# A change to a kernel

A Trainium2 kernel in raw Bass. Each change is traced through the code before it is run; then its result is given, and at the end why.

## The inputs

From the reference program:

~~~python
D_MODEL = 1024
BATCH = 1
SEQ = 512
DEPTH = 2
D_FF = 2816
N_SUB = 3
W_A = D_MODEL // 2
W_B = D_MODEL // 2
H_A = 8
DH_A = W_A // H_A
G_B = 8
DG_B = W_B // G_B
CONV_A = 4
CONV_B = 31
LRU_C = 8.0
W_C = D_MODEL
H_C = 8
DH_C = W_C // H_C
CHUNK = 128
EPS = 1e-6
_first_inputs = first_inputs
_narrow_inputs = first_inputs
GRID_W = 64
CTX_LEN = 256
N_EVEN = (DEPTH + 1) // 2
N_ODD = DEPTH // 2
RWKV_HEAD = 64
RWKV_HEADS = (3 * D_MODEL // 4) // RWKV_HEAD
RWKV_W = RWKV_HEADS * RWKV_HEAD
LORA_W = 64
LORA_A = 64
FOUR_GROUPS = 4
FOUR_W = D_MODEL - RWKV_W
FOUR_GROUP_W = FOUR_W // FOUR_GROUPS
MIX_W = RWKV_W + FOUR_W
N_SHIFT = 3 * RWKV_W + 2 * LORA_W + 2 * LORA_A
EVEN_IN = N_SHIFT + RWKV_W + 2 * FOUR_W
RWKV_GN_EPS = 64e-5
RET_HEADS = 8
RET_HEAD = D_MODEL // RET_HEADS
RET_W = RET_HEADS * RET_HEAD
ODD_IN = 4 * RET_W
RET_CHUNK = 128
ROPE_BASE = 10000.0
_drawn_inputs = setup_inputs
def setup_inputs(seed=0):
    out = dict(first_inputs(seed))
    for name, value in second_inputs(seed + 1).items():
        if name != "x":
            out[name + "_2"] = value
    return out
def setup_inputs(seed=0):
    import zlib
    import numpy as np
    out = dict(_drawn_inputs(seed))
    spreads = {}
    factors = {'ev_w2_2': 7.648,
     'ev_a2_2': 4.03,
     'ev_r_k_2': 3.781,
     'ev_lnx_g_2': 11.574,
     'ev_lnx_b_2': 28.88,
     'norm_post_2': 2.675}
    for name, (base, spread) in spreads.items():
        noise = np.random.default_rng([zlib.crc32(name.encode()), seed]).standard_normal(out[name].shape)
        drawn = base * np.exp(spread * noise) if base else spread * noise
        out[name] = __import__('jax').numpy.asarray(drawn.astype(out[name].dtype))
    for name, factor in factors.items():
        out[name] = (out[name] * factor).astype(out[name].dtype)
    return out
~~~

## The kernel

This version passes the check below. Parts that the changes do not touch are left out, as marked.

~~~python
from contextlib import ExitStack, contextmanager
import numpy as np
import concourse.bass as bass
from concourse import mybir
F32 = mybir.dt.float32
F32R = mybir.dt.float32r
ALU = mybir.AluOpType
ACT = mybir.ActivationFunctionType
AX = mybir.AxisListType
P = 128
D = 1024
DB = D // P
# ... lines 13 to 24 left out
DECAY = float(np.exp(-0.5))
CH = 128
RAW = 4
SPLIT = 2
ADA = 2
ADA_W = 256
FIRST_ADA = 8
# ... lines 32 to 38 left out
def loop(eng, lo, hi, step, body):
    turns = (hi - lo) // step
    if turns >= 2:
        with eng.Fori(0, turns) as t:
            for u in range(step):
                body(t * step + (lo + u), lo + u)
        lo += turns * step
    for i in range(lo, hi):
        body(i, i)
# ... lines 48 to 70 left out
for _page, _rows in enumerate(PARAM_PAGES):
# ... lines 72 to 80 left out
def constants():
    i = np.arange(P)
    c = np.zeros((P, CONST_W), np.float32)
    c[:, 0:128] = np.eye(P)
    c[:, 128:256] = 1.0
    c[:, 256:384] = (i[:, None] // 64) == (i[None, :] // 64)
    c[:, 384:388] = (i[:, None] % 4) == np.arange(4)[None, :]
    c[:, 388:390] = (i[:, None] % 2) == np.arange(2)[None, :]
# ... lines 89 to 91 left out
    c[:, 393:425] = (i[:, None] // 64) == (np.arange(32)[None, :] // 16)
    su = (i[:, None] < i[None, :]).astype(np.float32)
    iu = (i[:, None] <= i[None, :]).astype(np.float32)
    masks = np.stack([su, iu, su.T, iu.T]).astype(np.float32)
    levels = []
    for n in (1, 2, 4, 8, 16, 32, 64):
        same = (i[:, None] // (2 * n)) == (i[None, :] // (2 * n))
        m = same & ((i[:, None] // n) % 2 == 1) & ((i[None, :] // n) % 2 == 0)
        levels += [m, m.T]
    levels = np.stack(levels).astype(np.float32)
    strict = -np.tril(np.ones((32, 32), np.float32), -1)
    strict = np.ascontiguousarray(np.broadcast_to(strict.reshape(1, -1), (96, 1024)))
    dist = np.abs(i[:, None] - i[None, :]).astype(np.float32)
    def dft(n):
        a = 2 * np.pi * np.outer(np.arange(n), np.arange(n)) / n
        return np.cos(a), np.sin(a)
    c64, s64 = dft(64)
    feat = np.zeros((P, 256))
# ... lines 110 to 113 left out
    for n in (CTX, SEQ):
        cn, sn = dft(n)
        time.append((np.stack([cn, -sn]) / np.sqrt(n * 64.0)).astype(np.float32))
    half = 64
    tok = np.arange(SEQ)
    rc = np.stack([tok // GRID, tok % GRID], -1).astype(np.float32)
    inv = (np.float32(10000.0) ** (-np.arange(0, half, 2, dtype=np.float32) / half)).astype(np.float32)
    ang = (rc[:, :, None] * inv).astype(np.float32).reshape(SEQ, half).T
    cos, sin = np.cos(ang), np.sin(ang)
    rope = np.stack([np.concatenate([cos, cos]), np.concatenate([-sin, sin])]).astype(np.float32)
    posrow = np.stack([np.broadcast_to(i + 1.0, (P, P)), np.broadcast_to(P - i + 0.0, (P, P))])
    return {
        "const": c, "masks": masks, "levels": levels, "dist": dist, "strict": strict,
        "dft_feat": feat.astype(np.float32), "dft_ctx": time[0], "dft_lat": time[1],
        "rope": rope, "posrow": posrow.astype(np.float32),
    }
class Weights:
    def __init__(self):
        self.phases, self.total = [], 0
    def add(self, *segments):
        phase, n = [], self.total
        ada_before = sum(s.ada_n for p in self.phases for s in p)
        for turns, sources, ada, *count in segments:
            ada_n = (count[0] if count else turns) if ada else 0
            phase.append(Names(n=turns, sources=sources, per=len(sources), base=n,
                                         ada=ada, ada_n=ada_n, ada_base=FIRST_ADA + ada_before))
            n += turns * len(sources)
            ada_before += ada_n
        self.total = n
        self.phases.append(phase)
        return phase
def load_ada(sp, K, seg, i, s):
    m, slot = seg.ada_base + i, (seg.ada_base + s - FIRST_ADA) % ADA
    if seg.ada_base + s >= FIRST_ADA + ADA:
        sp.wait_ge(K.ada_used, m - (ADA - 1))
    sp.dma_start(K.ada_raw[:, slot], seg.ada(i)).then_inc(K.ada_landed[slot], 16)
def load_turn(sp, K, seg, i, s):
    for j, source in enumerate(seg.sources):
        n, first = seg.base + seg.per * i + j, seg.base + seg.per * s + j
        if first >= RAW:
            sp.wait_ge(K.lo_ready, n - (RAW - 1))
# ... lines 155 to 168 stand in the diff
        def turn(i, s, seg=seg):
            load_turn(sp, K, seg, i, s)
            if s < seg.ada_n:
                load_ada(sp, K, seg, i, s)
        if 0 < seg.ada_n < seg.n:
# ... lines 174 to 180 stand in the diff
    first = (seg.base + seg.per * s + j) // RAW + 1
    if isinstance(i, int):
        return 16 * first
    return (seg.base + seg.per * i + j - (seg.base + seg.per * s + j) % RAW) * (16 // RAW) + 16
def split_hi(act, K, seg, i, s, j, tiles):
    n, first = seg.base + seg.per * i + j, seg.base + seg.per * s + j
    act.wait_ge(K.landed[first % RAW], landed_value(seg, i, s, j))
    if first >= SPLIT:
        act.wait_ge(K.chunks_done, n - (SPLIT - 1))
    act.activation(K.w_hi[:, first % SPLIT, 0:tiles, :], K.raw[:, first % RAW, 0:tiles, :],
                   ACT.Copy).then_inc(K.hi_ready, 1)
def split_lo(pool, K, seg, i, s, j, tiles):
    n, first = seg.base + seg.per * i + j, seg.base + seg.per * s + j
    pool.wait_ge(K.hi_ready, n + 1)
    pool.tensor_tensor(K.w_lo[:, first % SPLIT, 0:tiles, :], K.raw[:, first % RAW, 0:tiles, :],
                       K.w_hi[:, first % SPLIT, 0:tiles, :].bitcast(F32),
                       ALU.subtract).then_inc(K.lo_ready, 1)
def split_next(eng, K, index, split):
    split(eng, K, K.weights.phases[index + 1][0], 0, 0, 0, 8)
def split_second(act, K, index):
    seg = K.weights.phases[index + 1][0]
    split_hi(act, K, seg, 0 if seg.per > 1 else 1, 0 if seg.per > 1 else 1, 1 if seg.per > 1 else 0, 8)
def early_weights(S, region, first):
    tiles = [region[:, q:q + 2, :].rearrange("p a (t c) -> p (a t) c", c=P) for q in range(first, first + 8, 2)]
    S.early = {2: tiles[0:2], 3: tiles[2:4]}
def early_hi(act, K, S, base, c):
    n = base + c
    act.wait_ge(K.landed[n % RAW], 16 * (n // RAW + 1))
    act.activation(S.early[c][HI], K.raw[:, n % RAW], ACT.Copy).then_inc(K.hi_ready, 1)
def early_lo(pool, K, S, base, c):
    n = base + c
    pool.wait_ge(K.hi_ready, n + 1)
    pool.tensor_tensor(S.early[c][LO], K.raw[:, n % RAW], S.early[c][HI].bitcast(F32), ALU.subtract).then_inc(K.lo_ready, 1)
def split_all(pool, K, phase, tiles, ahead=0):
    for g, (seg, counts) in enumerate(zip(phase, tiles)):
        step = RAW // int(np.gcd(RAW, seg.per))
        def body(i, s, seg=seg, counts=counts):
            for j in range(seg.per):
                if g or seg.per * s + j >= ahead:
                    split_lo(pool, K, seg, i, s, j, counts[j])
        lead = step if g == 0 and ahead else 0
        for i in range(lead):
            body(i, i)
        loop(pool, lead, seg.n, step, body)
def multiply(pe, K, seg, i, s, j, tiles, outs, moving, first=True, last=True, before=None):
    n, slot = seg.base + seg.per * i + j, (seg.base + seg.per * s + j) % SPLIT
    pe.wait_ge(K.lo_ready, n + 1)
    for k in range(tiles):
        if before:
            before(k)
        for p, (wp, ap) in enumerate(PASSES):
# ... lines 232 to 237 left out
def multiply_first(pe, K, S, n, outs, moving):
    chunks = [(K.w_hi[:, n % SPLIT], K.w_lo[:, n % SPLIT]), (K.w_hi[:, (n + 1) % SPLIT], K.w_lo[:, (n + 1) % SPLIT]),
              S.early[2]]
    for k in range(DB):
        pe.wait_ge(S.h_ready, k + 1)
        for c, w in enumerate(chunks):
            if k == 0:
                pe.wait_ge(K.lo_ready, n + c + 1)
            for p, (wp, ap) in enumerate(PASSES):
# ... lines 247 to 250 left out
def multiply_fourth(pe, K, S, n, out, moving):
    pe.wait_ge(K.lo_ready, n + 4)
    for k in range(DB):
        for p, (wp, ap) in enumerate(PASSES):
# ... lines 255 to 257 left out
def multiply_two(pe, K, n, outs, moving, before):
    lag = 2
    for k in range(DB + lag):
        for c, kc in ((0, k), (1, k - lag)):
# ... lines 262 to 267 left out
            for p, (wp, ap) in enumerate(PASSES):
# ... lines 269 to 273 left out
def multiply_last_apart(pe, K, n, outs, moving, before):
    def products(c, k):
        for p, (wp, ap) in enumerate(PASSES):
# ... lines 277 to 306 left out
def norm_pe(pe, N, K, banks, width, carried=False):
# ... lines 308 to 320 left out
def norm_dve(dve, N, K, banks, width, carried=False):
# ... lines 322 to 333 left out
def pre_act(act, K, S, mods, carried=False):
# ... lines 335 to 344 left out
def pre_dve(dve, K, S, mods, gain, banks, carried=False):
    width = width_of(mods)
    for n, (_, _, scale, _) in enumerate(mods):
# ... lines 348 to 360 left out
    for b in range(DB):
        if b >= 2:
            dve.wait_ge(S.h_ready, b - 1)
        for n, (sl, x, _, _) in enumerate(mods):
# ... lines 365 to 379 left out
def post_dve(dve, K, S, mods, gain, res, banks, after_pre=True, pre_count=None, before=None):
    width = width_of(mods)
    for n, (_, _, gate) in enumerate(mods):
# ... lines 383 to 386 left out
    for n, _ in enumerate(mods):
# ... lines 388 to 395 left out
    for b in range(DB):
        if b >= 2:
            dve.wait_ge((S.x_even, S.x_odd)[b % 2], b // 2)
        for n, (sl, _, _) in enumerate(mods):
# ... lines 400 to 407 left out
def post_pool(pool, K, S, mods, after_pre=True):
# ... lines 409 to 436 left out
def sums_pe(pe, K, out, src, start, stop, weights=None):
    weights = weights if weights is not None else K.ones[:, 0:32]
    for c in range(4):
        mm = pe.matmul(out[32 * c:32 * c + 32, 0:P], weights, src[:, c * P:(c + 1) * P], start=start, stop=stop)
# ... lines 441 to 461 left out
def quick_pre_act(act, K, S, base, shift, update=True):
# ... lines 463 to 474 left out
def quick_pre_dve(dve, K, S, shift, update=True):
# ... lines 476 to 516 left out
def quick_pre_pool(pool, K, S, base, update=True):
# ... lines 518 to 552 left out
def border_dve(dve, K, S, index, gate, gain, res, bank_of, bank, before=None):
# ... lines 554 to 611 left out
def quick_post_dve(dve, K, S, gate, gain, res, before=None):
# ... lines 613 to 677 left out
def wide_post_dve(dve, K, S, gates, gain, banks):
    for n, gate in enumerate(gates):
# ... lines 680 to 731 left out
def phase(K, *names, split=True):
    nc = K.nc
    with ExitStack() as ctx:
        S = Names()
        assert len(set(names)) == len(names) <= K.local_n, len(names)
        for k, name in enumerate(names):
# ... lines 738 to 744 left out
        S.sb = lambda name, shape, dt=F32: K.sbuf(ctx, name, shape, dt)
        S.psum = lambda name, shape, dt=F32: K.psum(ctx, name, shape, dt)
# ... lines 747 to 751 left out
    K.local0, K.other0 = K.other0, K.local0
def norm_names(group):
    return tuple(f"{group}.{n}" for n in NORM_SEMS)
def ada_sum(dve, K, steps, m, vecs, raw, part, acc):
    for k in range(DB):
        for v, vec in enumerate(vecs):
# ... lines 758 to 763 left out
            if v == len(vecs) - 1 and k == DB - 1:
# ... lines 765 to 769 left out
def ada_pe(pe, K, m, nv, acc, cols):
    pe.wait_ge(K.ada_used, m + 1)
    for v in range(nv):
        for half in range(2):
            mm = pe.matmul(cols[:, 2 * v + half:2 * v + half + 1], acc[:, v, half * P:(half + 1) * P], K.ones[:, 0:1],
                           start=True, stop=True)
    mm.then_inc(K.ada_total, 1)
# ... lines 777 to 783 left out
def ada_chunk(dve, K, S, seg, i, s, base):
    steps, source, m = Steps(dve, S.steps, base), seg.ada, seg.ada_base + i
    n, slot = m - FIRST_ADA, (seg.ada_base + s - FIRST_ADA) % ADA
    dve.wait_ge(K.ada_landed[slot], (n - slot) * (16 // ADA) + 16)
    ada_sum(dve, K, steps, m, source.use, K.ada_raw[:, slot], S.ada_part, K.ada_acc)
    def finish():
        ada_columns(dve, K, steps, m, source.bias(i), source.out(i), source.vecs, S.ada_cols)
        assert steps.n == ada_ops(source.vecs)
    return finish
def start_phase(K):
    nc, A = K.nc, K.A
    u0 = K.weights.phases[0][0]
    with phase(K, "const_in", "x_in", "turned", "copied", "x_turned", "x_copied", "silu_ready", "steps",
               "root_inv", "x_summed", "root_ready", *(f"first_landed{i}" for i in range(FIRST_ADA)), split=False) as S:
        S.rows_in = (K.pool_sem("rows_in0"), K.pool_sem("rows_in1"))
        xin = S.sb("x_in", [P, SEQ // P, D])
        first_raw = S.sb("first_ada", [P, FIRST_ADA, DB, ADA_W])
# ... lines 801 to 803 left out
        S.y = K.z
# ... lines 805 to 808 left out
        part = S.psum("ada_part", [P, 2, ADA_W])
        cols = [S.psum(f"ada_cols{i}", [P, 512]) for i in range(2)]
        col_of = lambda m: cols[m // (FIRST_ADA - 1)][:, 2 * m:2 * m + 2]
        acc = S.sb("first_sums", [P, FIRST_ADA, ADA_W])
        sums = K.sums
        with nc.Block() as block:
            @block.sync
            def _(sp):
                sp.dma_start(K.const[:], A["const"]).then_inc(S.const_in, 16)
                for m in range(FIRST_ADA):
                    sp.dma_start(first_raw[:, m], K.ada_src(0, m)).then_inc(first_landed[m], 16)
                load_ahead(sp, K, K.weights.phases[0])
            @block.scalar
            def _(act):
                act.dma_start(xin[:], A["x"].rearrange("a (t p) d -> p (a t) d", p=P)).then_inc(S.x_in, 16)
                act.wait_ge(S.copied, 2)
                for v, name in enumerate(("c", "c_2")):
# ... lines 826 to 838 left out
            def _(pool):
                for page, entries in enumerate(PARAM_PAGES):
# ... lines 841 to 850 left out
            def _(pe):
# ... lines 852 to 874 left out
                for m in range(FIRST_ADA):
                    ada_pe(pe, K, m, 1, acc[:, m:m + 1], col_of(m))
            @block.vector
            def _(dve):
# ... lines 879 to 889 left out
                for m in range(FIRST_ADA):
# ... lines 891 to 893 left out
                    if m == FIRST_ADA - 1:
# ... lines 895 to 900 left out
                dve.wait_ge(K.ada_total, FIRST_ADA - 1)
                for m in range(FIRST_ADA):
# ... lines 903 to 920 left out
def ffn_phase(K, index, layer, sub, which, carry=True):
    nc, A = K.nc, K.A
    seg = K.weights.phases[index]
    up, down = seg[:-1], seg[-1]
# ... lines 925 to 927 left out
    with phase(K, *norm_names("post"), *SUB_SEMS, *BORDER_SEMS, "silu_ready", "prod_ready",
               "hid_hi", "hid_ready", "steps", "lam_z", split=False) as S:
        S.ada_part = S.psum("ada_part", [P, 2, ADA_W])
        S.ada_cols = K.sums
        S.tp = [S.psum(f"scaled{i}", [P, 512]) for i in range(2)]
# ... lines 933 to 935 left out
        K.sq = S.sb("sq", [P, 2, SEQ])
        K.ssq = S.sb("ssq", [P, SEQ])
        S.h, S.y = K.h_first, K.z
        S.ssqz, S.cross = prod[:, 0, :], prod[:, 1, :]
        banks = [S.psum(f"acc{i}", [P, 512]) for i in range(3)] + [K.spare]
        down_bank = lambda n: banks[n % 4][:]
        S.side = S.ada_part.rearrange("p a b -> p (a b)")
        early_weights(S, hid[:, LO], FB - 8)
        update = index > 0
        with nc.Block() as block:
# ... lines 946 to 949 left out
            def _(pool):
                split_lo(pool, K, u0, 0, 0, 1, 8)
                quick_pre_pool(pool, K, S, u0.base, update)
                split_all(pool, K, [Names(n=FB, per=2, base=u0.base), down], [(8, 8), tiles], 4)
# ... lines 954 to 958 left out
            def _(act):
# ... lines 960 to 970 left out
                def turn(i, s):
                    if s:
                        split_up(i + 1, s + 1)
                    hidden(i, s)
                turn(0, 0)
                turn(1, 1)
                loop(act, 2, FB - 1, 2, turn)
# ... lines 978 to 991 left out
                        act.wait_ge(S.lam_z, 1)
                        act.activation(K.lam[:, 1], K.lam[:, 1], ACT.Exp, scale=-1.0).then_inc(S.lam_z, 1)
                if carry:
                    split_next(act, K, index, split_hi)
                act.wait_ge(K.chunks_done, down.base + 3 * DB)
                if carry:
                    border_act_last(act, K, S, down_bank(DB - 1))
                    split_second(act, K, index)
                else:
                    quick_post_act(act, K, S, down_bank(DB - 1))
            @block.tensor
            def _(pe):
                done = 0
                if update:
                    quick_pre_pe(pe, K, S, banks[1])
                for part in up:
                    def turn(i, s, part=part, done=done):
                        i, s = i + done, s + done
                        if s >= 2:
                            pe.wait_ge(S.prod_ready, i - 1)
                        hm = lambda p, k, sl: S.h[:, p, k, sl]
                        if s == 0:
                            multiply_first(pe, K, S, u0.base, [bank[:] for bank in banks[0:3]], hm)
                        elif s == 1:
                            multiply_fourth(pe, K, S, u0.base, banks[3][:], hm)
# ... lines 1017 to 1027 stand in the diff
                    done += part.n
                pe.wait_ge(S.prod_ready, FB - 1)
                def block_turn(n, s):
                    if s >= 4:
                        pe.wait_ge(S.post.sq_ready, n - 3)
                    for j in range(3):
                        if s == 0:
                            pe.wait_ge(S.hid_ready, (8, 16, FB)[j])
                        multiply(pe, K, down, n, s, j, tiles[j], [(banks[s % 4][:], LAT)],
                                 lambda p, k, sl, j=j: hid[:, p, 8 * j + k, sl], first=j == 0, last=j == 2)
                    if s < down.ada_n:
                        ada_pe(pe, K, down.ada_base + n, down.ada.vecs, K.ada_acc, S.ada_cols)
                for n in range(4):
                    block_turn(n, n)
                loop(pe, 4, DB, 4, block_turn)
                if carry:
                    border_pe(pe, K, S, banks[0], banks[1])
                else:
                    quick_post_pe(pe, K, S)
            @block.vector
            def _(dve):
                quick_pre_dve(dve, K, S, shift, update)
                done, base = 0, 0
                for part in up:
                    nv = part.ada.vecs if part.ada else 0
                    per = ada_ops(nv) if nv else 0
                    def turn(i, s, part=part, done=done, base=base, nv=nv, per=per):
                        if nv:
                            finish = ada_chunk(dve, K, S, part, i, s, i * per + base)
                        i, s = i + done, s + done
                        dve.wait_ge(S.silu_ready, i + 1)
                        dve.wait_ge(K.chunks_done, u0.base + 2 * i + 2)
                        dve.tensor_tensor(prod[:, s % 2, :], sil[:, s % 2, :], banks[2 * (s % 2) + 1][:],
                                          ALU.mult).then_inc(S.prod_ready, 1)
                        dve.wait_ge(S.hid_hi, i + 1)
                        dve.tensor_tensor(hid[:, LO, at(i, 1), :], prod[:, s % 2, :],
                                          hid[:, HI, at(i, 1), :].bitcast(F32),
                                          ALU.subtract).then_inc(S.hid_ready, 1)
                        if nv:
                            finish()
                    loop(dve, 0, part.n, 2, turn)
                    done += part.n
                    base += part.n * per
                def chunk(n):
                    if n < down.ada_n:
                        ada_chunk(dve, K, S, down, n, n, base + n * ada_ops(down.ada.vecs))()
                    elif index == 0 and n == down.ada_n:
                        lam = K.lam
                        steps = Steps(dve, S.steps, base + n * ada_ops(down.ada.vecs))
# ... lines 1077 to 1091 left out
def out_pe(pe, K, S, seg, operand, banks_of, ready, done=0):
    for n in range(done, DB):
# ... lines 1094 to 1097 left out
def out_act(act, K, S, seg, banks_of, width, first_split, quick=None):
# ... lines 1099 to 1113 left out
def mixer_ab_phase(K, index, layer, sub):
    nc, A = K.nc, K.A
    first_seg, out_seg = K.weights.phases[index][0], K.weights.phases[index][-1]
    in_seg = Names(n=16, per=1, base=first_seg.base)
    shift, scale, gate = (K.mod_cols(layer, sub, kind) for kind in range(3))
    HB = 4
    order = [("value", 0), ("gate", 0), ("value", 1), ("gate", 1), ("ax", 0), ("ax", 1), ("ax", 2), ("ax", 3),
             ("value", 3), ("gate", 3), ("value", 2), ("gate", 2), ("ag", 0), ("ag", 1), ("ag", 2), ("ag", 3)]
    v_order = [0, 1, 3, 2]
    with phase(K, *norm_names("post"), "scaled", "h_hi", "h_ready", "fac_ready", *BORDER_SEMS, "gate_ready", "v_ready", "ax_ready", "ag_ready",
# ... lines 1124 to 1126 left out
        K.sq = S.sb("sq", [P, 2, SEQ])
        K.ssq = S.sb("ssq", [P, SEQ])
# ... lines 1129 to 1140 left out
        S.h, ri, th, mf = K.h_first, K.r_i, K.tanh, K.m_full
        S.ssqz, S.cross = xc[:, 2, :], xc[:, 3, :]
        banks = [S.psum(f"acc{i}", [P, 512]) for i in range(3)] + [K.spare]
        S.tp = [S.psum(f"scaled{i}", [P, 512]) for i in range(2)]
# ... lines 1145 to 1149 left out
        S.side = stat[:]
# ... lines 1151 to 1153 left out
        with nc.Block() as block:
# ... lines 1155 to 1167 left out
            def _(act):
# ... lines 1169 to 1187 left out
                for n, (kind, i) in enumerate(order):
# ... lines 1189 to 1217 left out
                for b in range(HB):
                    for g, name in enumerate(("gate_br", "gate_bi")):
# ... lines 1220 to 1342 left out
            def _(dve):
# ... lines 1344 to 1347 left out
                done = 0
# ... lines 1349 to 1354 left out
                def conv_b(b, done, beside={}):
                    dve.wait_ge(S.v_ready, v_order.index(b) + 1)
                    for k in range(CONV_B):
# ... lines 1358 to 1360 left out
                        if k >= 2:
                            dve.wait_ge(S.conv_b, done - 1)
                            ins = dve.scalar_tensor_tensor(vc[:, b, :] if k == CONV_B - 2 else acc, src, col, acc,
                                                           ALU.mult, ALU.add)
                        else:
                            if done:
                                dve.wait_ge(S.conv_b, done)
# ... lines 1368 to 1370 left out
                        done += 1
                        if k in beside:
                            beside[k]()
                    dve.wait_ge(S.conv_b, done)
                    dve.tensor_tensor(vc[:, b, :], S.tp[0][:], vc[:, b, :], ALU.add).then_inc(S.conv_b, 1)
                    return done + 1
# ... lines 1377 to 1390 left out
                done = conv_b(0, done, {8: lambda: gated(1)})
                done = conv_b(1, done)
                gated(2)
                deviation(0)
                dve.wait_ge(S.conv_b, done)
# ... lines 1396 to 1416 left out
                done = conv_b(2, done)
                dve.wait_ge(S.conv_b, done)
# ... lines 1419 to 1453 left out
def mixer_c_phase(K, index, layer, sub):
    nc, A = K.nc, K.A
    values, gates, out_seg = K.weights.phases[index]
    in_seg = Names(n=2 * DB, per=1, base=values.base)
    shift, scale, gate = (K.mod_cols(layer, sub, kind) for kind in range(3))
    NC = SEQ // CH
    with phase(K, *norm_names("post"), "scaled", "h_hi", "h_ready", "fac_ready", *BORDER_SEMS, "z_ready", "mean_ps", "mean", "mean_spread",
               "dev_ready", "dev_sq", "var_ps", "std", "inv", "inv_spread", "vn_scaled", "vn_ready", "vt_ps", "vt_ready",
               "ws_ps", "ws_ready", "mix_ps", "m_full", "m_hi", "m_ready", split=False) as S:
        K.sq = S.sb("sq", [P, 2, SEQ])
        K.ssq = S.sb("ssq", [P, SEQ])
        S.ws_in, S.mask_in = K.pool_sem("ws_in"), K.pool_sem("mask_in")
# ... lines 1466 to 1472 left out
        S.h = K.h_first
        S.ssqz, S.cross = mf[:, 0, :], mf[:, 1, :]
# ... lines 1475 to 1479 left out
        S.tp = [S.psum(f"scaled{i}", [P, 512]) for i in range(2)]
        bank_of = lambda n: banks[n % 4] if n < DB else banks[n % 2]
        turn = lambda b: banks[2 + b % 2]
        mixp = S.tp
        S.side = stat[:]
# ... lines 1485 to 1656 left out
def output_phase(K):
    nc = K.nc
    with phase(K, "turned", "copied", "stored") as S:
# ... lines 1660 to 1702 left out
def even_in_phase(K, index, layer):
    nc, A, u = K.nc, K.A, K.u
    seg, four, gate_r, gate_f = K.weights.phases[index]
    late = [(four, 0, LATE_FOUR), (four, 1, LATE_FOUR + 1), (gate_r, 0, 0), (gate_r, 1, 1), (gate_f, 0, LATE_GATE_F)]
    following = K.weights.phases[index + 1][0]
    pre_mods = [(sl, x, K.mod2_cols(layer, v, 1), K.mod2_cols(layer, v, 0))
                for v, (sl, x) in enumerate(((LAT, K.x), (CON, K.xc)))]
    with phase(K, *norm_names("pre"), *SUB_SEMS, "ctx_in", "turned", "copied", "coef", "based", "shifted",
               "late_ready", "late_out0", "late_out1", "x_saved", "zeros", "blank", "x_squared", "x_summed", "x_root", "x_inv",
               "c_squared", "c_summed", "c_root", "c_inv", split=False) as S:
        K.sq = K.rows[:, 0:2, :]
        root_x, root_c = K.rows[:, 4, 0:P], K.rows[0:64, 5, 0:P]
        rows = K.mixed.rearrange("p (t d) -> p t d", t=CTX // P)
        S.h = K.h
# ... lines 1717 to 1725 left out
        with nc.Block() as block:
# ... lines 1727 to 1745 left out
            def _(act):
# ... lines 1747 to 1768 left out
                def turn(i, s):
                    base_turn(i, s)
                    split_hi(act, K, seg, i + SPLIT, s + SPLIT, 0, DB)
                act.wait_ge(S.coef, 1 + 4 + 2)
                loop(act, 0, SHIFT_BLOCKS - 4, 4, turn)
# ... lines 1774 to 1779 left out
                for n, (part, i, place) in enumerate(late):
# ... lines 1781 to 1790 left out
            def _(pe):
# ... lines 1792 to 1820 left out
                def turn(i, s):
                    if s >= 4:
                        pe.wait_ge(S.based, i - 3)
                        pe.wait_ge(S.shifted, i * 6 - 18)
                    multiply(pe, K, seg, i, s, 0, DB, outs(s), lambda p, k, sl: S.h[:, p, k, sl],
                             before=(lambda k: pe.wait_ge(S.h_ready, k + 1)) if s == 0 else None)
                for i in range(4):
                    turn(i, i)
                loop(pe, 4, SHIFT_BLOCKS, 4, turn)
                for n, (part, i, _) in enumerate(late):
# ... lines 1831 to 1837 left out
            def _(dve):
# ... lines 1839 to 1853 left out
                def add(i, dst, src, col, before):
                    if before is not None:
                        dve.wait_ge(S.shifted, i * 6 + before)
                    dve.scalar_tensor_tensor(dst, src, col, dst, ALU.mult, ALU.add).then_inc(S.shifted, 1)
                def turn(i, s):
                    dve.wait_ge(S.based, i + 1)
                    (L, _), (C, _) = outs(s)
                    one = at(i, 1)
                    grid = lambda ap: ap.rearrange("p (r c) -> p r c", c=GRID)
                    ul = u[:, one, LAT].rearrange("p a t -> p (a t)")
                    uc = u[:, one, CON].rearrange("p a t -> p (a t)")
                    c4 = [move4[:, m, one] for m in range(4)]
                    c2 = [move2[:, m, one] for m in range(2)]
                    add(i, grid(ul)[:, :, 1:], grid(L)[:, :, :-1], c4[0], None)
                    add(i, uc[:, 1:], C[:, :-1], c2[0], None)
                    add(i, grid(ul)[:, :, :-1], grid(L)[:, :, 1:], c4[1], 1)
                    add(i, uc[:, :-1], C[:, 1:], c2[1], 2)
                    add(i, ul[:, GRID:], L[:, :-GRID], c4[2], 3)
                    add(i, ul[:, :-GRID], L[:, GRID:], c4[3], 5)
                loop(dve, 0, SHIFT_BLOCKS, 4, turn)
# ... lines 1874 to 1882 left out
def even_scan_phase(K, index):
# ... lines 1884 to 1896 left out
    gate_r, gate_f = K.weights.phases[index]
    LATE = [(gate_r, i, 2 + i) for i in range(RB - 2)] + [(gate_f, 0, LATE_GATE_F + 1)]
    LATE_DONE = gate_f.base + 1
    with phase(K, "tables", "cleared", "late_ready", "late_out0", "late_out1", "pp", "pa", "pd", "pq", "omk", "lw", "low_ps", "low_copied", "low_out0",
# ... lines 1901 to 1979 left out
        with nc.Block() as block:
            @block.sync
            def _(sp):
                sp.dma_start(strict, A["strict"].rearrange("p (i j) -> p i j", i=N)).then_inc(S.tables, 16)
                def load(b):
                    for d in range(2):
                        for w, name in enumerate(("ev_w2_2", "ev_a2_2")):
# ... lines 1987 to 2031 left out
                load_turn(sp, K, gate_f, 0, 0)
# ... lines 2033 to 2070 left out
                load_ahead(sp, K, K.weights.phases[index + 1])
                sp.wait_ge(S.late_in, 64)
            @block.gpsimd
            def _(pool):
# ... lines 2075 to 2117 left out
                for n, (V, (early, late)) in enumerate(zip(U, HALVES)):
# ... lines 2119 to 2129 left out
            def _(pe):
                def prepare(c, n):
# ... lines 2132 to 2137 left out
                    def lora(w, t, *waits):
                        for sem, value in waits:
                            pe.wait_ge(sem, value)
                        for d, rows in enumerate(SIDES):
# ... lines 2142 to 2220 left out
                    def turn(d):
                        V, (early, late) = U[d], HALVES[d]
                        pe.wait_ge(V.da, total(c, k, DA, 4))
                        for h in range(2):
                            for a in SIDES:
                                mm = pe.matmul(V.wide[a, 1, h * 64:h * 64 + 64], V.x[a, h, :], K.ident[a, a],
                                               start=True, stop=True)
                        mm.then_inc(V.pa, 1)
                        for h in range(2):
                            mm = pe.matmul(V.wide[late, 0, h * 64:h * 64 + 64], V.bq[early, h, late], V.x[early, h, :],
                                           start=True, stop=True)
                        mm.then_inc(V.pa, 1)
# ... lines 2233 to 2337 left out
                for n, (seg, i, _) in enumerate(LATE):
# ... lines 2339 to 2423 left out
                    def turn(d):
                        V, (early, late) = U[d], HALVES[d]
                        act.wait_ge(V.pa, total(c, k, PA, 5))
                        act.activation(V.t[late, buf, :, late], V.wide[late, 1, 0:P].rearrange("p (h t) -> p h t", h=2),
                                       ACT.Copy).then_inc(V.aa, 1)
                        act.wait_ge(V.pa, total(c, k, PA, 6))
                        act.activation(V.y[late], V.wide[late, 0, 0:P].rearrange("p (h t) -> p h t", h=2),
                                       ACT.Copy).then_inc(V.aa, 1)
# ... lines 2432 to 2497 left out
            def _(dve):
# ... lines 2499 to 2503 left out
                def prepare(c, n):
# ... lines 2505 to 2509 left out
                    def done(ins):
                        ins.then_inc(S.pd, 1)
                    def sums(d, t):
# ... lines 2513 to 2519 left out
                        if t:
                            done(ins)
                    if n == 3:
# ... lines 2523 to 2525 left out
                        done(dve.tensor_scalar(kk, row(1), col("k_k"), None, ALU.mult))
                    if n == 9:
                        act("root")
                        done(dve.tensor_scalar(tmp, tmp, 1e-12, None, ALU.max))
                    places = (9, 10, 11, 19, 21, 22) if c > 1 else range(9, 15)
                    if n in places:
# ... lines 2532 to 2535 left out
                        if part == NCH - 1:
                            done(inverse)
                    if 11 <= n < 15:
                        sums((n - 11) % 2, (n - 11) // 2)
                    for d in range(2):
                        if n == 16 + d:
# ... lines 2542 to 2544 left out
                            done(dve.tensor_scalar(O.kt[d], O.rate[d], col("k_a"), omk[:, at(c, 1)], ALU.mult, ALU.add))
                        if n == 18 + d:
                            own(f"kt{d}")
                            done(dve.tensor_tensor(O.kt[d], O.kt[d], row(1), ALU.mult))
                        if n == 20 + 2 * d:
                            own(f"sum{d}")
                            done(dve.tensor_tensor(O.q[d], O.cs[d], O.q[d], ALU.subtract))
                    if n == 28:
                        dve.wait_ge(S.pq, prep("pool", c, "ksum"))
                        done(dve.scalar_tensor_tensor(tmp, tmp, col("r_k"), row(0), ALU.mult, ALU.mult))
                    if n == 32:
# ... lines 2556 to 2560 left out
                        done(ins)
# ... lines 2562 to 2585 left out
                    def turn(d):
                        V, (early, late) = U[d], HALVES[d]
                        dve.wait_ge(V.pa, total(c, k, PA, 5))
                        dve.tensor_copy(V.t[early, buf, :, early], V.wide[early, 1, 0:P].rearrange(
                            "p (h t) -> p h t", h=2)).then_inc(V.da, 1)
                    return take, keys, cross, join, turn
                def add(b, k, d):
                    O, V, way = B[b % 3], U[d], cols(d, k)
                    ch = ORDER[d][k]
                    dve.wait_ge(V.ps, total(b, k, PS, 4))
                    fresh = V.low[:, 3 * P:3 * P + 64]
                    if k:
                        was = ORDER[d][k - 1]
                        new = dve.scalar_tensor_tensor(V.sc[:], V.sc[:], O.wlast[:, d, was:was + 1], fresh, ALU.mult, ALU.add)
                    else:
                        new = dve.tensor_copy(V.sc[:], fresh)
                    new.then_inc(V.ds, 1)
                    oc = u[:, at(b, 1), way].rearrange("p a t -> p (a t)")
                    dve.tensor_tensor(oc, oc, V.low[:, 2 * P:3 * P], ALU.add).then_inc(V.ds, 1)
                    dve.wait_ge(V.ds, total(b, k, DS, 2))
                    dve.scalar_tensor_tensor(V.s.rearrange("p (h c) -> p h c", h=2), heads(V.sc), O.wlast[:, d, ch:ch + 1],
                                             K.bd64.rearrange("p (h c) -> p h c", h=2), ALU.mult,
                                             ALU.mult).then_inc(V.ds, 1)
# ... lines 2609 to 2678 left out
def even_out_phase(K, index, layer):
    nc, A, u = K.nc, K.A, K.u
    (seg,) = K.weights.phases[index]
    post_mods = [(sl, x, K.mod2_cols(layer, v, 2)) for v, (sl, x) in enumerate(((LAT, K.x), (CON, K.xc)))]
    NT, NL, NF = TOK // P, SEQ // P, 2
    with phase(K, *norm_names("post"), *SUB_SEMS, *CARRY_SEMS, "c_odd", "x_in", "tables", "zc_ps", "zc_ready", "gn_dev", "gn_const",
# ... lines 2685 to 2693 left out
        K.roots = S.sb("norm_roots", [P, THIRD])
        mo = S.sb("m", [P, 2, DB, TOK], F32R)
        S.y = u
# ... lines 2697 to 2876 left out
def odd_phase(K, index, layer):
    nc, A = K.nc, K.A
    seg0, seg1, seg2, out_seg = K.weights.phases[index]
    pre_mods = [(sl, x, K.mod2_cols(layer, v, 1), K.mod2_cols(layer, v, 0))
                for v, (sl, x) in enumerate(((LAT, K.x), (CON, K.xc)))]
# ... lines 2882 to 2888 left out
    number = {(h, kind): n for n, (_, _, _, h, kind) in enumerate(chunks)}
    with phase(K, *norm_names("pre"), *norm_names("post"), *SUB_SEMS, "tables", "logits", "decay_tables", "lg", "steps",
# ... lines 2891 to 2893 left out
        K.sq = S.sb("sq", [P, 2, TOK])
        K.ssq, K.var = S.sb("ssq", [P, SEQ]), S.sb("var", [P, SEQ])
# ... lines 2896 to 2898 left out
        S.y = S.sb("y", [P, DB, SEQ])
# ... lines 2900 to 2924 left out
        R = [*K.spread, S.psum("ret2", [P, 512])]
# ... lines 2926 to 2931 left out
        with nc.Block() as block:
# ... lines 2933 to 2960 left out
            def _(act):
# ... lines 2962 to 2994 left out
                def context_tokens(h):
                    act.wait_ge(S.turned, 3 * h + 2)
                    act.activation(vt[:, 4:6, :].rearrange("p c d -> p (c d)"), R[1][:, 0:256], ACT.Copy)
                    for d in range(2):
                        for n, c in enumerate(((4, 5), (5, 4))[d]):
# ... lines 3000 to 3074 left out
            def _(pe):
# ... lines 3076 to 3110 left out
                def products(h):
                    for d, bank, copied in ((0, R[1], 2), (1, R[0], 3)):
# ... lines 3113 to 3116 left out
                        for n, c in enumerate(((0, 1, 2), (3, 2, 1))[d]):
# ... lines 3118 to 3174 left out
                def turn(h, kind):
                    dst = (q, k)[kind][:, h % 2, LAT]
                    dve.wait_ge((S.q_swapped, S.k_swapped)[kind], 32 * h + 32)
                    if h >= 2:
                        dve.wait_ge(S.o_ps, h - 1)
                    if h or kind:
                        dve.wait_ge(S.roped, 2 * h + kind)
                    part = swapped[kind]
                    steps(dve.tensor_tensor(part, part, halves(rope[:, 1, :]), ALU.mult))
                    dve.tensor_tensor(dst, plain[:, kind, :], rope[:, 0, :], ALU.mult).then_inc(S.rot_read, 1)
                    dve.wait_ge(S.rot_read, 2 * h + kind + 1)
                    dve.tensor_tensor(halves(dst), halves(dst), part, ALU.add).then_inc(S.roped, 1)
# ... lines 3187 to 3253 left out
class AdaSource:
    def __init__(self, weights, first, use, bias, out):
        self.w = weights.rearrange("(k p) c -> p k c", p=P)
        self.first, self.use, self.vecs = first, use, len(use)
# ... lines 3258 to 3266 left out
        K.xc = K.sbuf(ctx, "x_context", [P, DB, CTX])
        K.u = K.sbuf(even, "u", [P, SHIFT_BLOCKS, TOK])
        K.feat = K.sbuf(even, "dft_feat", [P, 2 * P])
# ... lines 3270 to 3284 left out
        K.spread = [K.psum(ctx, f"factors{i}", [P, 512]) for i in range(2)]
        even_out_phase(K, first + 2, 0)
    odd_phase(K, first + 3, 1)
def build(nc, A, out):
    with ExitStack() as ctx:
        K = Names(nc=nc, A=A, out=out, serial=0)
# ... lines 3291 to 3296 left out
        K.sbuf, K.psum = sbuf, psum
        sb = lambda name, shape, dt=F32: sbuf(ctx, name, shape, dt)
        sem = lambda name: ctx.enter_context(nc.semaphore(name))
        K.pool_sem = sem
        K.x = sb("x", [P, DB, SEQ])
        K.raw = sb("w_raw", [P, RAW, DB, P])
        K.params = sb("params", [P, len(PARAM_PAGES) * P])
        K.const = sb("const", [P, CONST_W])
        K.mods = sb("mods", [P, 144])
        K.mods2 = sb("mods2", [P, 2, 48])
        K.cact = sb("c_act", [P, 3, DB])
        K.fac = sb("fac", [P, 2, DB])
        K.fac2 = sb("fac2", [P, 2, DB])
        K.rstd = sb("norm_factors", [P, TOK // P])
# ... lines 3311 to 3313 left out
        K.ident, K.ones, K.bd64 = const("ident"), const("ones"), const("bd64")
        K.shift4, K.shift2, K.pos, K.rpos = const("shift4"), const("shift2"), const("pos"), const("rpos")
        K.eps, K.half = const("eps"), const("half")
        def pcol(name, n):
            return K.params[:, PARAM_AT[name]:PARAM_AT[name] + n]
        K.pcol = pcol
# ... lines 3320 to 3322 left out
        K.mod_cols = mod_cols
# ... lines 3324 to 3326 left out
        K.mod2_cols = mod2_cols
        K.x_dram = nc.dram_tensor("x_wait", (P, DB, SEQ), F32, kind="Internal").ap()
        K.xc_dram = nc.dram_tensor("x_context_wait", (P, DB, CTX), F32, kind="Internal").ap()
        K.low_dram = nc.dram_tensor("low_wait", (2, TOK // CH, 2, 4 * (32 * CH + 32)), F32, kind="Internal").ap()
        K.inverse_dram = nc.dram_tensor("inverse_wait", (2, 2, TOK // CH, 2, CH * CH // 2), F32, kind="Internal").ap()
        K.late_dram = nc.dram_tensor("late_wait", (EVEN_BLOCKS - SHIFT_BLOCKS, P, TOK), F32, kind="Internal").ap()
# ... lines 3333 to 3336 left out
        K.norm_buffers = norm_buffers
        K.landed = [sem(f"landed{i}") for i in range(RAW)]
        K.hi_ready, K.lo_ready, K.chunks_done = sem("hi_ready"), sem("lo_ready"), sem("chunks_done")
        K.ada_landed = [sem(f"ada_landed{i}") for i in range(ADA)]
        K.ada_used, K.ada_total = sem("ada_used"), sem("ada_total")
        K.local_n = 60
        local = [nc.alloc_semaphore(name=f"local{i}") for i in range(2 * K.local_n)]
        K.local0, K.other0 = local[0].num, local[K.local_n].num
# ... lines 3345 to 3375 left out
            return [(0, src.shape[0], src)]
        K.rows = rows
        K.row_loads = sum(len(page) for page in PARAM_PAGES)
        def ada1(layer, first):
            return AdaSource(A["ada_w"][layer], first, (0,), pcol(f"ada_b{layer}", 72),
                             lambda v: K.mods[:, 72 * layer:72 * layer + 72])
        def ada2(layer, first):
            return AdaSource(A["ada_w_2"][layer], first, (1, 2), pcol("ada_b_2", 48)[:, 24 * layer:24 * layer + 24],
                             lambda v: K.mods2[:, v, 24 * layer:24 * layer + 24])
        K.ada_src = lambda layer, m: ada1(layer, 0)(m)
        W = K.weights = Weights()
        def columns(w):
            w = w.rearrange("(k p) c -> p k c", p=P)
            return lambda j: w[:, :, at(j * P, P)]
        def ffn_weights(layer, which, parts, *down_ada):
            up = columns(A["ffn_w13"][layer, which])
            down = A["ffn_w2"][layer, which].rearrange("(k p) c -> p k c", p=P)
            segs, t0 = [], 0
            for turns, ada in parts:
                segs.append((turns, [lambda i, t0=t0: up(i + t0), lambda i, t0=t0: up(i + (t0 + FB))], ada))
                t0 += turns
            segs.append((DB, [lambda n, a=a, b=b: down[:, a:b, at(n * P, P)]
                              for a, b in ((0, 8), (8, 16), (16, FB))], *(down_ada or (None,))))
            return segs
        def proj(w, first, n):
# ... lines 3401 to 3415 stand in the diff
        W.add(proj(even, GATE_R + 2, RB - 2), proj(even, GATE_F + 1, 1))
        W.add(proj(A["ev_w_out_2"][0], 0, DB))
        odd = columns(A["od_w_in_2"][0])
        W.add((1, [lambda i, j=j: odd(i + HEADS * j) for j in range(3)], None),
              (HEADS - 1, [*(lambda i, j=j: odd(i + (HEADS * j + 1)) for j in range(3)), lambda i: odd(i + HEADS * 3)], None),
              (1, [lambda i: odd(i + (HEADS * 4 - 1))], None), proj(A["od_w_out_2"][0], 0, DB))
        K.ada_raw = None
        with ExitStack() as first:
            K.ada_raw = sbuf(first, "ada_raw", [P, ADA, DB, ADA_W])
            K.ada_acc = sbuf(first, "ada_acc", [P, 2, ADA_W])
            K.root = sbuf(first, "norm_roots", [P, P])
            K.lam = sbuf(first, "lam", [P, 6, 4])
            K.sums, K.spare = psum(first, "sums", [P, 512]), psum(first, "spare", [P, 512])
            K.x_sums = sbuf(first, "x_sums", [P, P])
            K.root_next = sbuf(first, "next_roots", [P, P])
            K.scale = sbuf(first, "next_scale", [P, DB])
            with ExitStack() as c:
                K.h_first = sbuf(c, "h", [P, 2, DB, SEQ], F32R)
            with ExitStack() as c:
                K.r_i = sbuf(c, "r_i", [P, 2, DB // 2, SEQ])
                K.tanh = sbuf(c, "tanh", [P, DB // 2, SEQ])
                K.m_full = sbuf(c, "m_full", [P, DB // 2, SEQ])
            K.z = sbuf(first, "z", [P, DB, SEQ])
            sbuf(first, "rest_of_h", [P, DB, SEQ])
            K.w_hi = sbuf(first, "w_hi", [P, SPLIT, DB, P], F32R)
# ... lines 3441 to 3455 left out
def kernel(**inputs):
# ... lines 3457 to 3460 left out
    for name, a in [*((n, inputs[n]) for n in NAMES), *constants().items()]:
        a = np.ascontiguousarray(a)
# ... lines 3463 to 3468 left out
~~~

## The check

Each version is built for the chip and then run in the instruction-level simulator with its race detector on. The run must end, and the outputs must be finite and agree with the reference within bounds. A version can fail by a data race, a semaphore race, a deadlock, NaN or inf, wrong values, a read of memory that it has not written, or a refusal by the build. The simulator fills memory that was never written with NaN and refuses most reads of bytes that still belong to an earlier tile.

## Change 1, to the kernel above

~~~diff
--- before.py
+++ after.py
@@ -155,14 +155,19 @@
         src = source(i)
         sp.dma_start(K.raw[:, first % RAW, 0:src.shape[1], :], src).then_inc(K.landed[first % RAW], 16)
 def load_ahead(sp, K, phase):
-    seg = phase[0]
-    for i in range(RAW // seg.per):
-        load_turn(sp, K, seg, i, i)
-    if seg.ada:
-        load_ada(sp, K, seg, 0, 0)
+    left = RAW // phase[0].per
+    for seg in phase:
+        out = min(left, seg.n)
+        for i in range(out):
+            load_turn(sp, K, seg, i, i)
+        if out and seg.ada:
+            load_ada(sp, K, seg, 0, 0)
+        left -= out
 def weights_sp(sp, K, index, ahead=True):
-    for k, seg in enumerate(K.weights.phases[index]):
-        out = RAW // seg.per if k == 0 else 0
+    left = RAW // K.weights.phases[index][0].per
+    for seg in K.weights.phases[index]:
+        out = min(left, seg.n)
+        left -= out
         if seg.ada:
             for i in range(1, out):
                 load_ada(sp, K, seg, i, i)
@@ -174,7 +179,10 @@
             for i in range(out, seg.n):
                 turn(i, i)
         else:
-            loop(sp, out, seg.n, RAW // int(np.gcd(RAW, seg.per)), turn)
+            lead = ADA if seg.ada_base + out < FIRST_ADA + ADA and seg.ada_n else out
+            for i in range(out, lead):
+                turn(i, i)
+            loop(sp, lead, seg.n, RAW // int(np.gcd(RAW, seg.per)), turn)
     if ahead and index + 1 < len(K.weights.phases):
         load_ahead(sp, K, K.weights.phases[index + 1])
 def landed_value(seg, i, s, j):
@@ -1017,11 +1025,9 @@
                         else:
                             for j in range(2):
                                 multiply(pe, K, u0, i, s, j, 8, [(banks[2 * (s % 2) + j][:], LAT)], hm)
-                        if part.ada and s == 1:
-                            ada_pe(pe, K, part.ada_base, part.ada.vecs, K.ada_acc, S.ada_cols)
-                        if part.ada and s:
+                        if part.ada:
                             ada_pe(pe, K, part.ada_base + i - done, part.ada.vecs, K.ada_acc, S.ada_cols)
-                    lead = 2 if done == 0 else 0
+                    lead = min(max(2 - done, 0), part.n)
                     for i in range(lead):
                         turn(i, i)
                     loop(pe, lead, part.n, 2, turn)
@@ -3401,15 +3407,15 @@
             w = columns(w)
             return (n, [lambda i: w(i + first)], None)
         ab = columns(A["ab_w_in"][0])
-        W.add(*ffn_weights(0, 0, [(22, ada1(0, 8))], ada1(0, 30), 6))
+        W.add(*ffn_weights(0, 0, [(1, None), (21, ada1(0, 8))], ada1(0, 29), 7))
         W.add((2, [lambda i: ab(i + 8), lambda i: ab(i + 12)], None), proj(A["ab_w_in"][0], 4, 4),
               (1, [lambda i: ab(i + 11), lambda i: ab(i + 15)], None),
               (1, [lambda i: ab(i + 10), lambda i: ab(i + 14)], None),
               proj(A["ab_w_in"][0], 0, 4), proj(A["ab_w_out"][0], 0, DB))
-        W.add(*ffn_weights(0, 1, [(22, ada1(1, 0))], ada1(1, 22), 7))
-        W.add(*ffn_weights(1, 0, [(7, ada1(1, 29)), (12, ada2(0, 0)), (3, None)]))
+        W.add(*ffn_weights(0, 1, [(1, None), (21, ada1(1, 0))], ada1(1, 21), 8))
+        W.add(*ffn_weights(1, 0, [(1, None), (7, ada1(1, 29)), (12, ada2(0, 0)), (2, None)]))
         W.add(proj(A["c_w_in"][0], DB, DB), proj(A["c_w_in"][0], 0, DB), proj(A["c_w_out"][0], 0, DB))
-        W.add(*ffn_weights(1, 1, [(12, ada2(1, 0)), (10, None)]))
+        W.add(*ffn_weights(1, 1, [(2, None), (12, ada2(1, 0)), (8, None)]))
         first_even = len(W.phases)
         even = A["ev_w_in_2"][0]
         W.add(proj(even, 0, SHIFT_BLOCKS), proj(even, FOUR, 2), proj(even, GATE_R, 2), proj(even, GATE_F, 1))
~~~

### Trace

1. The diff, hunk by hunk.
 - `load_ahead` and `weights_sp` spread a budget `left = RAW // phase[0].per` over segments. They touch `K.raw`, `K.landed`, `K.ada_raw` and `K.ada_landed`.
 - The dynamic branch of `weights_sp` gains a static `lead`.
 - PE turns in `ffn_phase` do one `ada_pe` per turn that has ada, and `lead` becomes `min(max(2 - done, 0), part.n)`. They touch `banks[0..3]`, `K.ada_acc` and `K.sums`.
 - The weight tables begin each ffn with parts without ada (1, 1, 1 and 2 turns). Down counts go 6 to 7 in phase 0 and 7 to 8 in phase 2.

2. Do the ada numbers still cover every column? Phase 0 gives chunks 8..28 in `up` and 29..35 in `down`, with m 8..35. Phase 2 gives 0..20 and 21..28, with m 36..64. Phase 3 gives 29..35 (m 65..71), then ada2 with m 72..83. Phase 5 has m 84..95. Totals per phase are 28, 29, 19 and 12, as before. Nothing is missed or doubled.

3. `load_ahead` on phase 0 has left 2. Segment 0 takes out 1 and loads n 0, 1. Segment 1 takes out 1 and loads n 2, 3, then `load_ada` with m 8, slot 0. At `down`, out is 0. `first` is 0..3, so no wait applies and slots 0..3 are distinct. For mixer_ab the first segment has n 2, per 2, so out is 2 and the rest 0. For odd, `4 // 3` is 1, with n 1. Both equal the old behaviour.

4. `weights_sp` on phase 0, segment 1: `seg.ada_base + out` is 9, below 10, so lead is 2. `turn(1, 1)` loads n 4, 5 after lo_ready 1 and 2, then m 9 into ada slot 1 with no wait, and that slot is fresh. The loop from 2 to 21 has 9 pairs with s 2, 3. `ada_base + s` is 10, 11, so the wait `m - 1` is emitted. Raw slots for s 2 are 6 % 4 = 2 and 3, and the period is 4 chunks. The leftover i 20 has first 42, slot 2, as dynamic counting would give. The `lead` exists exactly because s 1 would emit no wait inside a Fori. Segment 0 has `ada_n` 0, so its lead is out.

5. Phase 3, segment 1: load_ahead loads m 65, slot 1, waiting for ada_used 64. The loop from 1 to 7 has 3 pairs, s 1, 2, and ada slots alternate 0, 1. Phase 5: segment 0 takes both turns and segment 1 starts with out 0, so its m 84 is loaded by `turn(0)`. Could SP block raw loads behind ada? For m 67 it waits for ada_used 66, given by DVE global turn 1, whose raw chunks were loaded ahead. No cycle.

6. Phase 2 `down` now has ada_n 8 equal to n, so it leaves the static branch. `loop(sp, 0, 8, 4, turn)` is a Fori of two trips. Raw period is 12 chunks, divisible by 4, and ada period is 4, divisible by 2. `seg.ada_base + s` is at least 57, so waits are present. The sources take a dynamic index already in phases without down ada.

7. PE, phase 0. Part 0: lead 1 and `turn(0,0)` is `multiply_first`. Part 1: done 1, lead 1, and `turn(0,0)` becomes i 1, s 1, `multiply_fourth`, then `ada_pe` with m 8. The loop from 1 to 21 has s 2, 3, with `prod_ready` waits i - 1 and alternating banks. The last i is 21. Phase 5 has lead 2, then done 2 and lead 0. The case s 1 never falls inside a Fori.

8. Does DVE agree? Turn 0 has nv 0. Global turn 1 runs `ada_chunk` (ada_used up), then waits for silu and products, then `finish`, which waits on the PE total. PE gives it after `multiply_fourth`, which depends on no DVE work beyond the pre norm. Turn 2 on DVE starts after `finish`, so `K.ada_acc` and `K.sums` are not overwritten early. `base` stays 0 after part 0, and steps then run i * per. `prod` parity uses s + done and step 2, so it is constant.

9. Now the down tail. PE `block_turn` does `ada_pe` for s < `down.ada_n`, so phase 2 does it for n 7 too, waiting for ada_used m + 1. DVE must call `chunk(7)`. In phase 0, `elif index == 0 and n == down.ada_n` moves the lam work from n 6 to n 7, which also needs `chunk(7)`. The calls of `chunk` are left out. The old counts used calls 0..6 only, in both phases: 6 ada plus lam, and 7 ada. Nothing printed shows an eighth call.

10. The ACT side of lam: `act.wait_ge(S.lam_z, 1)` and the `Exp` sit two levels inside the function body, which looks like an `if` inside a loop over down blocks. After that loop comes `act.wait_ge(K.chunks_done, down.base + 3 * DB)`, and `border_act_last(act, K, S, down_bank(DB - 1))` or `quick_post_act` handles block 7 alone. So the loop most likely covers n 0..6. If its test is `n == down.ada_n`, value 7 never occurs, the `Exp` is never issued, and a DVE step awaiting the second `lam_z` never ends. If the test names block 6, ACT waits there for `lam_z`, which may itself follow block 6's work. The header is left out, so this is likely rather than certain.

11. Other readers of the first segment: `split_next` and `split_second` use per 2 with i 0, j 0 and 1, valid for a one-turn segment. Pool uses `Names(n=FB, per=2, base=u0.base)`, unaffected by the parts. No tile grows, so space does not change.

12. Weighing: the load, slot and PE arithmetic all close, the riskiest being the Fori wait omission, closed by `lead = ADA if ...`. What stays open is the eighth down slot: old work filled n 0..6 exactly, and the printed ACT tail sets block 7 apart. A missing `chunk(7)` or a skipped lam `Exp` would leave PE or DVE waiting for ever. The forecast is a hang, held with moderate confidence because the deciding lines are left out.

Verdict before the run: it deadlocks (chance of passing: 48 in 100).

### Result

The version passed the check. It also gave the right result on a Trainium2 chip.

## Why change 1 passed

A near version failed with a data race:

~~~text
RaceCondition: Single-core race (core 0)
WRITE(ada_raw_11) without proper synchronization with prior op WRITE(ada_raw_11) that updates ada_landed1 to 16, but this WRITE only waited on ada_landed1 >= 0. Both are SDMA packets (numbered per (queue, engine) ring, over the whole run, in the order their producers registered them): prior is packets on HWDGE queue of SP (qSPDynamicHW) engines 0,1,2,3,4,5,6,7,8,9,10,11,12,13,14,15 (#16 on engine 0); current is packets on HWDGE queue of SP (qSPDynamicHW) engines 0,1,2,3,4,5,6,7,8,9,10,11,12,13,14,15 (#22 on engine 0): same ring (engine 0), but no packet from #16 up to (not including) #22 carri [cut]
[cut]
~~~

From that version to this one:

~~~diff
--- before.py
+++ after.py
@@ -180,5 +180,8 @@
                 turn(i, i)
         else:
-            loop(sp, out, seg.n, RAW // int(np.gcd(RAW, seg.per)), turn)
+            lead = ADA if seg.ada_base + out < FIRST_ADA + ADA and seg.ada_n else out
+            for i in range(out, lead):
+                turn(i, i)
+            loop(sp, lead, seg.n, RAW // int(np.gcd(RAW, seg.per)), turn)
     if ahead and index + 1 < len(K.weights.phases):
         load_ahead(sp, K, K.weights.phases[index + 1])
~~~

The easiest place to break was the ada load inside the SP `Fori` of phase 0. `load_ada` decides at build time, from `s`, whether to emit its wait: `if seg.ada_base + s >= FIRST_ADA + ADA`. Segment 1 has `ada_base` 8 and `out` 1. In the near version its loop therefore starts at 1 and traces the body once with s 1 and s 2. For s 1 the test is 9 >= 10, so that half of the body has no `K.ada_used` wait on any trip. Trip 0 writes m 9 into slot 1, and trip 1 writes m 11 into the same slot with nothing waited.

The message names this pair. Counting SP transfers from 0 (const, eight first loads, n 0..3, m 8, n 4, n 5) puts m 9 at #16. Then n 6, n 7, m 10, n 8, n 9 make m 11 #22. It reports only `ada_landed1 >= 0` as waited.

In this version `lead = ADA if seg.ada_base + out < FIRST_ADA + ADA and seg.ada_n else out` gives 2. m 9 is loaded by a static `turn(1, 1)` into a fresh slot, and the loop starts at s 2, where 10 >= 10 emits the wait; m 11 then waits for `ada_used` 10. The rule that one traced body serves every trip comes from the code's `loop`, the race rule from the message. The version also gave the right result on the chip.

The trace in hindsight. Step 9 went wrong. It took the old counts, "calls 0..6 only", as the range over which DVE calls `chunk`, and read the lack of a printed eighth call as a missing one. The old counts show which values had work, not which were called. The printed code leaned the other way: `chunk` tests `n < down.ada_n` and `n == down.ada_n` for itself, so it can be called with idle values, and PE's `block_turn` visits all DB blocks under the same kind of test. `border_dve` and `quick_post_dve` also take a `before` argument, a likely place for work beside the last block.

Step 10 built on this, supposing that the `Exp` is skipped or that ACT waits in a cycle; the pass refutes both. Step 12 then ranked an unsupported hang above the closed arithmetic.

Step 4 was right, and its numbers recount correctly: it named the wait that s 1 would lack and the line that supplies it.

To carry over. When a weight segment is split so that a dynamic loop starts at a lower index, check each wait chosen at build time from `s`: the first traced turn must already be past the threshold, or its wait is missing on every trip.
